# A change to a kernel

A Trainium2 kernel in Tile for eight cores. Each change is traced through the code before it is run; then its result is given, and at the end why.

## The inputs

From the reference program:

~~~python
D_MODEL = 1024
BATCH = 1
SEQ = 512
DEPTH = 1
CHUNK = 64
LEFT_CHUNKS = 8
BAND = LEFT_CHUNKS + 1
EPS = 1e-5
D_FF = 2816
SSD_HEADS = 16
SSD_HEAD_DIM = 64
SSD_INNER = SSD_HEADS * SSD_HEAD_DIM
SSD_GROUPS = 2
SSD_STATE = 128
CONV_WIDTH = 4
CONV_DIM = SSD_INNER + 2 * SSD_GROUPS * SSD_STATE
ATT_HEADS = 8
ATT_HEAD_DIM = 64
ATT_INNER = ATT_HEADS * ATT_HEAD_DIM
MAX_REL = 256
MIX_WIDTH = SSD_INNER + ATT_INNER
PROJ_DIM = SSD_INNER + CONV_DIM + SSD_HEADS + 3 * ATT_INNER
kernel_name = "hybrid_ssd_chunkattn_macaron_block"
_drawn_inputs = setup_float32
def setup_float32(seed: int = 0) -> dict:
    key = jax.random.key(0)
    ks = jax.random.split(key, 24)
    def nrm(k, shape, scale):
        return jax.random.normal(k, shape, jnp.float32) * scale
    def gain(k, n):
        return 1.0 + nrm(k, (DEPTH, n), 0.02)
    u = jax.random.uniform(ks[10], (DEPTH, SSD_HEADS), jnp.float32)
    dt0 = jnp.exp(u * (np.log(0.1) - np.log(0.001)) + np.log(0.001))
    dt_bias = dt0 + jnp.log(-jnp.expm1(-dt0))
    a_log = jnp.log(jax.random.uniform(ks[11], (DEPTH, SSD_HEADS), jnp.float32, 1.0, 16.0))
    return {
        "x": nrm(ks[0], (BATCH, SEQ, D_MODEL), 1.0),
        "ffn1_norm": gain(ks[1], D_MODEL),
        "ffn1_w_gate": nrm(ks[2], (DEPTH, D_MODEL, D_FF), D_MODEL ** -0.5),
        "ffn1_w_up": nrm(ks[3], (DEPTH, D_MODEL, D_FF), D_MODEL ** -0.5),
        "ffn1_w_down": nrm(ks[4], (DEPTH, D_FF, D_MODEL), D_FF ** -0.5),
        "mix_norm": gain(ks[5], D_MODEL),
        "w_in": nrm(ks[6], (DEPTH, D_MODEL, PROJ_DIM), D_MODEL ** -0.5),
        "conv_w": nrm(ks[7], (DEPTH, CONV_WIDTH, CONV_DIM), CONV_WIDTH ** -0.5),
        "conv_b": nrm(ks[8], (DEPTH, CONV_DIM), 0.02),
        "dt_bias": dt_bias,
        "a_log": a_log,
        "d_skip": 1.0 + nrm(ks[12], (DEPTH, SSD_HEADS), 0.1),
        "ssd_norm": gain(ks[13], SSD_INNER),
        "rel_bias": nrm(ks[14], (DEPTH, ATT_HEADS, 2 * MAX_REL + 1), 0.1),
        "w_out": nrm(ks[15], (DEPTH, MIX_WIDTH, D_MODEL), MIX_WIDTH ** -0.5),
        "ffn2_norm": gain(ks[16], D_MODEL),
        "ffn2_w_gate": nrm(ks[17], (DEPTH, D_MODEL, D_FF), D_MODEL ** -0.5),
        "ffn2_w_up": nrm(ks[18], (DEPTH, D_MODEL, D_FF), D_MODEL ** -0.5),
        "ffn2_w_down": nrm(ks[19], (DEPTH, D_FF, D_MODEL), D_FF ** -0.5),
        "final_norm": 1.0 + nrm(ks[20], (D_MODEL,), 0.02),
    }
def setup_float32(seed=0):
    import zlib
    import numpy as np
    out = dict(_drawn_inputs(seed))
    spreads = {}
    factors = {'ffn1_norm': 5.128,
     'mix_norm': 2.827,
     'conv_b': 13.781,
     'ssd_norm': 25.174,
     'rel_bias': 24.893,
     'ffn2_norm': 22.628,
     'final_norm': 25.744,
     'd_skip': 36.316}
    for name, (base, spread) in spreads.items():
        noise = np.random.default_rng([zlib.crc32(name.encode()), seed]).standard_normal(out[name].shape)
        drawn = base * np.exp(spread * noise) if base else spread * noise
        out[name] = __import__('jax').numpy.asarray(drawn.astype(out[name].dtype))
    for name, factor in factors.items():
        out[name] = (out[name] * factor).astype(out[name].dtype)
    return out
def setup_inputs():
    return {k: jnp.asarray(v).astype(jnp.bfloat16) for k, v in setup_float32(0).items()}
~~~

## The kernel

This version passes the check below.

~~~python
from concourse import mybir, bass
BF = mybir.dt.bfloat16
F32 = mybir.dt.float32
ALU = mybir.AluOpType
ACT = mybir.ActivationFunctionType
AX = mybir.AxisListType
D = 1024
SEQ = 512
FF = 2816
FPC = FF // 8
MT = [(0, 128), (128, 128), (256, 96)]
PROJ = 4112
EPS = 1e-5
NEG = -1e30
T, To, C, J, W = 256, 32, 4, 2, 256
ALL8 = [list(range(8))]
def input_shard_spec():
    core = ("core_a", "core_b", "hbm")
    return {
        "ffn1_w_gate": (None, None, core),
        "ffn1_w_down": (None, core, None),
        "ffn1_w_up": (None, None, core),
        "ffn2_w_gate": (None, None, core),
        "ffn2_w_up": (None, None, core),
    }
class K:
    def __init__(self, tc, ins, outs):
        self.tc, self.nc, self.ins, self.out = tc, tc.nc, ins, outs[0]
        self.table = None
    def sb(self, shape, dt, name):
        return self.cp.tile(shape, dt, name=name)
    def masks(self):
        nc = self.nc
        g = nc.gpsimd
        def fill_where(t, n, expr_base, cm, step, op, fill):
            g.affine_select(
                out=t, in_=t, pattern=[[step, n]], compare_op=op, fill=fill, base=expr_base, channel_multiplier=cm
            )
        self.identf = self.sb([128, 128], F32, "identf")
        g.memset(self.identf[:], 0.0)
        fill_where(self.identf[:], 128, 0, 1, -1, ALU.not_equal, 1.0)
        self.ident = self.sb([128, 128], BF, "ident")
        self.flip = self.sb([128, 128], BF, "flip")
        g.memset(self.flip[:], 0.0)
        fill_where(self.flip[:], 128, -127, 1, 1, ALU.not_equal, 1.0)
        self.tri = self.sb([128, 128], F32, "tri")
        g.memset(self.tri[:], 1.0)
        fill_where(self.tri[:], 128, 0, -1, 1, ALU.is_ge, 0.0)
        self.ones = self.sb([128, 128], F32, "ones")
        g.memset(self.ones[:], 1.0)
        self.onesr = self.sb([1, T], BF, "onesr")
        g.memset(self.onesr[:], 1.0)
        self.onesb = self.sb([128, 128], BF, "onesb")
        g.memset(self.onesb[:], 1.0)
        self.ntri = self.sb([128, 128], F32, "ntri")
        g.memset(self.ntri[:], 1.0)
        fill_where(self.ntri[:], 128, -1, 1, -1, ALU.is_ge, 0.0)
        self.maskn = self.sb([128, 128], F32, "maskn")
        g.memset(self.maskn[:], 0.0)
        fill_where(self.maskn[:], 128, 0, -1, 1, ALU.is_ge, NEG)
        self.mhalf = self.sb([128, 1], F32, "mhalf")
        g.memset(self.mhalf[:], -0.5)
        for n_tok in (To,):
            c = self.sb([128, 128], F32, "comb")
            g.memset(c[:], 0.0)
            n = 128 // n_tok
            for k in range(-(n - 1), n):
                fill_where(c[:], 128, k * n_tok, 1, -1, ALU.not_equal, 1.0)
            self.comb = c
    def load_early(self):
        nc, ins = self.nc, self.ins
        sp, ac = nc.sync, nc.scalar
        self.switch("silu_and_others")
        self.spid = spid = sp.partition_id()
        apid = ac.partition_id()
        self.paced = []
        self.wo = self.sb([128, 8, D], BF, "wo")
        self.x64 = self.sb([64, D], BF, "x64")
        sp.dma_start(out=self.x64[0:32, :], in_=ins["x"][0, bass.ds(spid * To, To), :])
        ac.dma_start(out=self.x64[32:64, :], in_=ins["x"][0, bass.ds(T + apid * To, To), :])
        self.nrows = self.sb([32, 128], BF, "nrows")
        self.crows = self.sb([12, 128], BF, "crows")
        self.cbrow = self.sb([1, 384], BF, "cbrow")
        for i, n in enumerate(("ffn1_norm", "mix_norm", "ffn2_norm", "ssd_norm")):
            ac.dma_start(out=self.nrows[8 * i : 8 * i + 8, :], in_=ins[n][0, :].rearrange("(k p) -> k p", p=128))
        self.wgu = [self.sb([128, 2, 4, FPC], BF, f"gu{q}") for q in range(2)]
        self.load_gu("ffn1")
    def load_small(self):
        nc, ins, sp, pid = self.nc, self.ins, self.nc.sync, self.spid
        offs = [pid * 128, 1024 + (pid // 4) * 128, 1280 + (pid // 4) * 128]
        for i, o in enumerate(offs):
            sp.dma_start(out=self.crows[4 * i : 4 + 4 * i, :], in_=ins["conv_w"][0, :, bass.ds(o, 128)])
            sp.dma_start(
                out=self.cbrow[:, 128 * i : 128 * i + 128], in_=ins["conv_b"][0, bass.ds(o, 128)].unsqueeze(0)
            )
        self.hd = self.sb([128, 8], BF, "hd")
        sp.dma_start(out=self.hd[:, 0:2], in_=ins["dt_bias"][0:1, bass.ds(pid * 2, 2)].to_broadcast([128, 2]))
        sp.dma_start(out=self.hd[:, 2:4], in_=ins["a_log"][0:1, bass.ds(pid * 2, 2)].to_broadcast([128, 2]))
        for h in range(2):
            sp.dma_start(
                out=self.hd[h * 64 : (h + 1) * 64, 4:5],
                in_=ins["d_skip"][0:1, bass.ds(pid * 2 + h, 1)].to_broadcast([64, 1]),
            )
        self.er = self.sb([1, 640], BF, "ext_row")
        sp.dma_start(out=self.er[:, 0:384], in_=ins["rel_bias"][0, bass.ds(pid, 1), 129:513])
    def load_toe(self):
        self.toe = self.sb([128, 512], BF, "toe")
        a = self.ext[0:1, 0:512]
        self.nc.gpsimd.dma_start(out=self.toe[:], in_=bass.AP(a.tensor, a.offset, [[1, 128], [1, 512]]))
    def wdma(self, out, in_):
        d = self.nc.sync.dma_start(out=out, in_=in_)
        self.paced.append(d)
        if len(self.paced) > 2:
            self.tc.add_manual_dep(
                d.ins,
                self.paced[-3].ins.name,
                mybir.DependencyInfo(mybir.DependencyClass.Sync, mybir.DependencyReason.DATA),
                reason="pacing",
            )
    def load_gu(self, f):
        for q in range(2):
            for j, n in enumerate(("gate", "up")):
                w = self.ins[f"{f}_w_{n}"][0, q * 512 : (q + 1) * 512, :].rearrange("(k p) c -> p k c", p=128)
                if f == "ffn1":
                    self.paced.append(self.nc.sync.dma_start(out=self.wgu[q][:, j], in_=w))
                else:
                    self.wdma(out=self.wgu[q][:, j], in_=w)
    def load_down1(self):
        self.wd1 = []
        for m, (o, n) in enumerate(MT):
            t = self.sb([n, D], BF, f"wd1{m}")
            self.wdma(out=t[:], in_=self.ins["ffn1_w_down"][0, o : o + n, :])
            self.wd1.append(t)
    def load_down2(self):
        w = self.ins["ffn2_w_down"][0].rearrange("(r f) d -> f r d", r=8)
        self.wd2 = []
        for m, (o, n) in enumerate(MT):
            t = self.sb([n, 8, D], BF, f"wd2{m}")
            for h in range(8):
                self.wdma(out=t[:, h, :], in_=w[o : o + n, h, :])
            self.wd2.append(t)
    def load_win(self):
        sp, p = self.nc.sync, self.spid
        w = self.ins["w_in"][0].rearrange("(k p) c -> p k c", p=128)
        specs = [
            ("vd", [(0, 2576 + 1024 + p * 64, 64), (64, 2560 + p * 2, 2)], 66),
            ("qk", [(0, 2576 + p * 64, 64), (64, 2576 + 512 + p * 64, 64)], 128),
            ("B", [(0, 2048 + (p // 4) * 128, 128)], 128),
            ("C", [(0, 2304 + (p // 4) * 128, 128)], 128),
            ("x", [(0, 1024 + p * 128, 128)], 128),
            ("z", [(0, p * 128, 128)], 128),
        ]
        self.win = {}
        for n, parts, width in specs:
            t = self.sb([128, 8, width], BF, f"win_{n}")
            for o, off, cnt in parts:
                self.wdma(out=t[:, :, o : o + cnt], in_=w[:, :, bass.ds(off, cnt)])
            self.win[n] = t
    def load_late(self):
        ins = self.ins
        self.woa = self.sb([128, 4, D], BF, "woa")
        for r in range(8):
            self.wdma(out=self.wo[:, r, :], in_=ins["w_out"][0, 128 * r : 128 * r + 128, :])
        for r in range(4):
            self.wdma(out=self.woa[:, r, :], in_=ins["w_out"][0, 1024 + 128 * r : 1152 + 128 * r, :])
    def load_final(self):
        self.fnw = self.sb([128, W], BF, "fnw")
        for c in range(C):
            self.wdma(
                out=self.fnw[c * To : (c + 1) * To, :],
                in_=self.ins["final_norm"][c * W : (c + 1) * W].unsqueeze(0).to_broadcast([To, W]),
            )
    def switch(self, name):
        if self.table != name:
            self.nc.scalar.preload_act_table_set(name)
            self.table = name
    def silu(self, *a, **k):
        self.switch("silu_and_others")
        self.nc.scalar.activation(*a, ACT.Silu, **k)
    def tanh(self, out, in_, **k):
        if self.table not in ("silu_and_others", "exp_and_others"):
            self.switch("exp_and_others")
        self.nc.scalar.activation(out, in_, ACT.Tanh, **k)
    def half_silu(self, out, p, scale):
        th = self.wp.tile([128, T], F32, name="th")
        self.tanh(th[:], p, scale=scale)
        self.nc.vector.scalar_tensor_tensor(out, th[:], 1.0, p, ALU.add, ALU.mult)
    def explog(self, out, in_, f, **k):
        if f == ACT.Ln:
            self.switch("natural_log_exp_and_others")
        elif self.table not in ("natural_log_exp_and_others", "exp_and_others"):
            self.switch("exp_and_others")
        self.nc.scalar.activation(out, in_, f, **k)
    def next_sem(self):
        s = self.cc.sems[self.semi]
        self.semi += 1
        return s
    def send(self, dst, src, **pat):
        sem = self.next_sem()
        inc = self.cc.remote_dma_broadcast_einops(dst, src, remote_sem=sem, **pat)
        self.cc.wait_inc(sem, inc, acquire=[dst])
    def gather(self, dst, src):
        self.send(dst[:], src[:], repeat="R p f -> S p R f")
    def scatter(self, dst, src):
        self.send(dst[:], src[:], rearrange="R p S f -> S p R f")
    def rstd(self, ms_psum, n, tag):
        nc = self.nc
        ms = self.wp.tile([128, 1], F32, name=f"ms{tag}")
        nc.vector.tensor_scalar(ms[:n], ms_psum, 1.0 / D, EPS, ALU.mult, ALU.add)
        r = self.wp.tile([128, 1], F32, name=f"rstd{tag}")
        nc.gpsimd.tensor_tensor(r[:n], ms[:n], self.mhalf[:n], ALU.pow)
        return r
    def start(self, gs):
        nc = self.nc
        self.vec = self.sb([128, 44], F32, "vec")
        g = gs[0]
        junk = self.wo[0:64, 0, :]
        ss = self.wp.tile([64, 1], F32, name="ss64")
        nc.scalar.activation(junk, self.x64[:], ACT.Square, accum_out=ss[:])
        px = g.tp()
        for k in range(8):
            nc.tensor.transpose(px[:, k * 64 : (k + 1) * 64], self.x64[:, k * 128 : (k + 1) * 128], self.ident[0:64, 0:64])
        r = self.rstd(ss[:], 64, "s")
        xn = self.wo[0:64, 1, :]
        nc.vector.tensor_scalar(xn, self.x64[:], r[0:64, 0:1], None, ALU.mult)
        pv = gs[1].tp()
        nc.tensor.transpose(pv[:, 0:32], self.nrows[:], self.ident[0:32, 0:32])
        nc.vector.tensor_copy(self.vec[:, 0:32], pv[:, 0:32])
        pt = gs[1].tp()
        for k in range(8):
            nc.tensor.transpose(pt[:, k * 64 : (k + 1) * 64], xn[:, k * 128 : (k + 1) * 128], self.ident[0:64, 0:64])
        def pick(p, i):
            v = p[:, 0:512].rearrange("p (c j t) -> p j c t", c=C, j=J)
            return v[:, :, :, i * To : (i + 1) * To]
        for i, g in enumerate(gs):
            hs = self.xp.tile([128, W], BF, name=f"hs{g.gi}")
            nc.vector.tensor_tensor(hs[:].rearrange("p (j c t) -> p j c t", j=J, c=C), pick(pt, i), g.wcols(0), ALU.mult)
            self.gather(g.ha, hs)
        for i, g in enumerate(gs):
            g.xT = self.xp.tile([128, W], BF, name=f"xT{g.gi}")
            nc.vector.tensor_copy(g.xT[:].rearrange("p (j c t) -> p j c t", j=J, c=C), pick(px, i))
    def prep(self, g):
        nc = self.nc
        pv = g.tp()
        nc.tensor.transpose(pv[:, 0:12], self.crows[:], self.ident[0:12, 0:12])
        nc.vector.tensor_copy(self.vec[:, 32:44], pv[:, 0:12])
        nc.vector.tensor_scalar(self.cbrow[:], self.cbrow[:], 0.5, None, ALU.mult)
        self.cdiag = self.sb([128, 12, 128], BF, "cdiag")
        for i in range(12):
            nc.vector.tensor_scalar(self.cdiag[:, i, :], self.ident[:], self.vec[:, 32 + i : 33 + i], 0.5, ALU.mult, ALU.mult)
        self.dsk = self.sb([128, 1], F32, "dsk")
        nc.vector.tensor_copy(self.dsk[:], self.hd[:, 4:5])
        self.dtb = self.sb([128, 2], F32, "dtb")
        nc.vector.tensor_copy(self.dtb[:], self.hd[:, 0:2])
        er = self.er
        ef = self.sb([1, 1], F32, "ext_last")
        nc.vector.tensor_copy(ef[:], er[:, 383:384])
        nc.vector.tensor_scalar(er[:, 384:640], er[:, 384:640], ef[:, 0:1], None, ALU.add)
        self.ext = nc.dram_tensor("ext_bias", [1, 640], BF)
        nc.gpsimd.dma_start(out=self.ext[:, :], in_=er[:])
    def prep_bias(self, g):
        nc = self.nc
        bb = g.mm()
        for d in range(4):
            nc.tensor.matmul(
                bb[:, (3 - d) * 128 : (4 - d) * 128],
                lhsT=self.toe[:, d * 128 : (d + 1) * 128],
                rhs=self.flip[:],
                start=True,
                stop=True,
            )
        self.bb = self.sb([128, 512], F32, "bb")
        nc.scalar.copy(self.bb[:], bb[:])
        nc.vector.memset(self.bb[0:64, 448:512], NEG)
    def run(self):
        tc, nc = self.tc, self.nc
        E = mybir.EngineType
        with (
            tc.sbuf_pool(name="const", bufs=1) as self.cp,
            tc.sbuf_pool(name="xchg", bufs=1) as self.xp,
            tc.sbuf_pool(name="work", bufs=2) as self.wp,
            tc.psum_pool(name="pmm", bufs=4) as self.pmm,
            tc.psum_pool(name="pone", bufs=1) as self.pone,
        ):
            gs = [Group(self, gi) for gi in range(2)]
            self.semi = 0
            with tc.collective(
                replica_groups=ALL8, shared_outs=[t[:] for g in gs for t in g.shared], sems=24
            ) as self.cc:
                with tc.manual_schedule(engines={E.PE, E.DVE, E.Activation, E.Pool}):
                    self.load_early()
                    self.wrm = self.sb([128, 512], BF, "wrm")
                    nc.vector.memset(self.wrm[:], 0.0)
                    self.masks()
                    nc.vector.tensor_copy(self.ident[:], self.identf[:])
                    for n, shape, dt in (
                        ("dt", [128, 4, 2], F32),
                        ("da", [128, 4, 2], F32),
                        ("v", [128, 4, 2, 64], BF),
                        ("qT", [64, SEQ], BF),
                        ("kT", [64, SEQ], BF),
                        ("BT", [128, SEQ], BF),
                        ("CT", [128, SEQ], BF),
                        ("sT", [128, SEQ], BF),
                        ("xdt", [128, 4, 128], BF),
                    ):
                        setattr(self, n, self.sb(shape, dt, n))
                    self.pre = {n: self.sb([128, 3 + SEQ], BF, f"pre_{n}") for n in "BCx"}
                    self.load_small()
                    self.load_down1()
                    self.load_win()
                    self.start(gs)
                    self.load_late()
                    for n in "BCx":
                        nc.vector.memset(self.pre[n][:, 0:3], 0.0)
                    nc.vector.memset(self.er[:, 384:640], 0.0)
                    A, B = gs
                    self.script(A, B)
    def warm(self, g, n):
        p = g.acc()
        for i in range(n):
            self.nc.tensor.matmul(p[:], lhsT=self.wrm[:, 0:128], rhs=self.wrm[:], start=True, stop=True)
    def script(self, A, B):
        self.warm(A, 9)
        for m in range(3):
            A.up(m)
        B.up(0)
        A.down1(0)
        A.down1(1)
        B.up(1)
        self.prep(A)
        B.up(2)
        self.load_toe()
        A.sum1()
        A.nrm()
        B.down1(0)
        A.nrm2()
        B.down1(1)
        A.nrm3()
        self.load_gu("ffn2")
        self.load_down2()
        self.load_final()
        self.prep_bias(B)
        A.rows()
        self.switch("natural_log_exp_and_others")
        A.vd()
        A.proj("B")
        A.dtc()
        A.qk()
        B.sum1()
        B.nrm()
        A.proj("C")
        A.proj("x")
        B.nrm2()
        A.cum()
        B.nrm3()
        A.scores(0)
        A.decay()
        A.scores(1)
        A.conv("B", 1)
        A.conv("C", 2)
        A.conv("x", 0)
        A.z()
        self.switch("natural_log_exp_and_others")
        B.rows()
        B.vd()
        A.cb(0)
        B.proj("B")
        A.pv(0)
        B.qk()
        A.xtok()
        A.cb(1)
        B.dtc()
        A.pv(1)
        A.yd()
        A.yout()
        A.att()
        B.proj("C")
        B.cum()
        B.proj("x")
        A.oy()
        B.decay()
        A.oa()
        B.scores(0)
        A.o3()
        B.scores(1)
        A.o4()
        self.switch("silu_and_others")
        B.conv("B", 1)
        B.conv("C", 2)
        B.conv("x", 0)
        B.pv(0)
        B.z()
        B.pv(1)
        B.cb(0)
        A.up(0, True)
        B.cb(1)
        B.att()
        B.xtok()
        B.cb(2)
        B.cb(3)
        B.yd()
        B.yout()
        A.up(1, True)
        B.oa()
        A.up(2, True)
        B.oy()
        A.down2(0)
        B.o3()
        A.down2(1)
        B.o4()
        A.down2(2)
        A.x3()
        B.up(0, True)
        A.f1()
        B.up(1, True)
        A.f2()
        B.up(2, True)
        A.store()
        B.down2(0)
        B.down2(1)
        B.down2(2)
        B.x3()
        B.f1()
        B.f2()
        B.store()
class Group:
    def __init__(self, k, gi):
        self.k, self.nc, self.gi = k, k.nc, gi
        self.xa = None
        self.t0 = gi * T
        self.tt0 = gi * 2
        self.cols = slice(gi * T, gi * T + T)
        x = lambda shape, n: k.xp.tile(shape, BF, name=f"{n}{gi}")
        self.ha = x([128, 8, W], "ha")
        self.pr = [x([128, 8, 4 * To], f"pr{h}_") for h in range(2)]
        self.gr = [x([n, 8, To], f"gr{m}_") for m, (o, n) in enumerate(MT)]
        self.ar = x([128, 8, To], "ar")
        self.yr = x([128, 8, To], "yr")
        self.shared = [self.ha, *self.pr, *self.gr, self.ar, self.yr]
    def mm(self):
        return self.k.pmm.tile([128, 512], F32, name="mm")
    def acc(self):
        return self.k.pone.tile([128, 512], F32, name=f"acc{self.gi}")
    def tp(self):
        return self.k.pone.tile([128, 1024], BF, name=f"tp{self.gi}")
    def xt(self, shape, dt, name):
        return self.k.xp.tile(shape, dt, name=f"{name}{self.gi}")
    def w(self, shape, dt, name):
        return self.k.wp.tile(shape, dt, name=name)
    def wcols(self, o):
        v = self.k.vec[:, o : o + 8].rearrange("p (c j) -> p j c", c=C)
        return v.unsqueeze(3).to_broadcast([128, J, C, To])
    def kts(self):
        for j in range(J):
            for c in range(C):
                o = (j * C + c) * To
                yield c * J + j, self.ha[:, :, o : o + To]
    def up(self, m, second=False):
        k, nc = self.k, self.nc
        o, n = MT[m]
        p = self.mm()
        for which in range(2):
            for i, (kt, rhs) in enumerate(self.kts()):
                nc.tensor.matmul(
                    p[:n, which * T : (which + 1) * T],
                    lhsT=k.wgu[kt // 4][:, which, kt % 4, o : o + n],
                    rhs=rhs,
                    start=(i == 0),
                    stop=(i == 7),
                )
        s = self.w([128, T], BF, "silu")
        k.silu(s[:n], p[:n, 0:T])
        gt = self.xt([n, 8, To], BF, f"gt{m}_")
        nc.vector.tensor_tensor(gt[:].rearrange("p s t -> p (s t)"), s[:n], p[:n, T : 2 * T], ALU.mult)
        if m == 0:
            self.gt = []
        self.gt.append(gt)
        if second:
            k.scatter(self.gr[m], gt)
    def down1(self, half):
        k, nc = self.k, self.nc
        order = [c * J + j for j in range(J) for c in range(C)]
        pt = k.xp.tile([128, 8, 4, To], BF, name=f"part{half}")
        for pair in range(2):
            ps = self.mm()
            for i in range(2):
                kt = order[4 * half + 2 * pair + i]
                for m in range(3):
                    nc.tensor.matmul(
                        ps[:, i * T : (i + 1) * T],
                        lhsT=k.wd1[m][:, kt * 128 : (kt + 1) * 128],
                        rhs=self.gt[m][:].rearrange("p s t -> p (s t)"),
                        start=(m == 0),
                        stop=(m == 2),
                    )
            dst = pt[:, :, 2 * pair : 2 * pair + 2, :].rearrange("p s k t -> p k s t")
            src = ps[:, 0 : 2 * T].rearrange("p (k s t) -> p k s t", k=2, s=8)
            if pair == 0:
                nc.vector.tensor_copy(dst, src)
            else:
                nc.scalar.copy(dst, src)
        k.send(self.pr[half][:], pt[:].rearrange("p s k t -> p s (k t)"), rearrange="R p S f -> S p R f")
    def sum1(self):
        k, nc = self.k, self.nc
        self.x1T = self.xt([128, W], F32, "x1T")
        sm = self.mm()
        for half in range(2):
            cs = slice(half * 128, (half + 1) * 128)
            for r in range(8):
                nc.tensor.matmul(sm[:, cs], lhsT=k.ident[:], rhs=self.pr[half][:, r, :], start=(r == 0), stop=(r == 7))
        nc.vector.scalar_tensor_tensor(self.x1T[:], sm[:, 0:W], 0.5, self.xT[:], ALU.mult, ALU.add)
    def nrm(self):
        nc = self.nc
        self.sq = self.w([128, 8, To], BF, "nsq")
        nc.scalar.activation(self.sq[:].rearrange("p k t -> p (k t)"), self.x1T[:], ACT.Square)
        self.xw = self.w([128, J, C, To], BF, "xw")
        v = self.x1T[:].rearrange("p (j c t) -> p j c t", j=J, c=C)
        nc.vector.tensor_tensor(self.xw[:], v, self.wcols(8), ALU.mult)
    def nrm2(self):
        k, nc = self.k, self.nc
        p = self.mm()
        for i in range(8):
            nc.tensor.matmul(p[0:To, 0:1], lhsT=self.sq[:, i, :], rhs=k.onesb[:, 0:1], start=(i == 0), stop=(i == 7))
        r = k.rstd(p[0:To, 0:1], To, "n")
        self.dgn = self.w([To, To], F32, "ndg")
        nc.vector.tensor_scalar(self.dgn[:], k.identf[0:To, 0:To], r[0:To, 0:1], None, ALU.mult)
    def nrm3(self):
        k, nc = self.k, self.nc
        r = self.mm()
        nc.tensor.matmul(r[:, 0:To], lhsT=k.ones[0:To, :], rhs=self.dgn[:], start=True, stop=True)
        hs = self.xt([128, W], BF, "hs")
        nc.vector.tensor_tensor(
            hs[:].rearrange("p (k t) -> p k t", k=8),
            self.xw[:].rearrange("p j c t -> p (j c) t"),
            r[:, 0:To].unsqueeze(1).to_broadcast([128, 8, To]),
            ALU.mult,
        )
        k.gather(self.ha, hs)
    def rows(self):
        k, nc = self.k, self.nc
        p = self.mm()
        for j in range(J):
            nc.tensor.transpose(p[:, j * 128 : (j + 1) * 128], self.x1T[:, j * 128 : (j + 1) * 128], k.identf[:])
        self.x1 = self.xt([128, W], F32, "x1")
        nc.scalar.copy(self.x1[:], p[:, 0:W])
    def project(self, n):
        p = self.mm()
        for i, (kt, rhs) in enumerate(self.kts()):
            self.nc.tensor.matmul(p[:, 0:T], lhsT=self.k.win[n][:, kt, :], rhs=rhs, start=(i == 0), stop=(i == 7))
        return p
    def vd(self):
        k, nc, tt = self.k, self.nc, self.tt0
        p = self.mm()
        for i in range(2):
            for n, (kt, rhs) in enumerate(self.kts()):
                for c in range(C):
                    nc.tensor.matmul(
                        p[c * To : (c + 1) * To, i * 66 : (i + 1) * 66],
                        lhsT=rhs[:, i * C + c, :],
                        rhs=k.win["vd"][:, kt, :],
                        start=(n == 0),
                        stop=(n == 7),
                        skip_group_check=True,
                    )
        self.pvd = p[:, 0:132].rearrange("p (n c) -> p n c", c=66)
    def dtc(self):
        k, nc, tt, pv = self.k, self.nc, self.tt0, self.pvd
        if self.gi == 0:
            k.an = k.sb([128, 2], F32, "an")
            k.explog(k.an[:], k.hd[:, 2:4], ACT.Exp)
            nc.vector.tensor_scalar(k.an[:], k.an[:], -1.0, None, ALU.mult)
        sh = [128, 2, 2]
        bc = lambda t: t[:].unsqueeze(1).to_broadcast(sh)
        u, ab, ex, ln, mx = (self.w(sh, F32, n) for n in ("dt_u", "dt_ab", "dt_ex", "dt_ln", "dt_mx"))
        self.dt = k.dt[:, tt : tt + 2, :]
        da = k.da[:, tt : tt + 2, :]
        nc.vector.tensor_tensor(u[:], pv[:, :, 64:66], bc(k.dtb), ALU.add)
        nc.vector.scalar_tensor_tensor(ab[:], u[:], -1.0, u[:], ALU.mult, ALU.max)
        k.explog(ex[:], ab[:], ACT.Exp, scale=-1.0)
        k.explog(ln[:], ex[:], ACT.Ln, bias=1.0)
        nc.vector.tensor_scalar(mx[:], u[:], 0.0, None, ALU.max)
        nc.vector.tensor_copy(k.v[:, tt : tt + 2], pv[:, :, 0:64].unsqueeze(2).to_broadcast([128, 2, 2, 64]))
        nc.vector.tensor_tensor(self.dt, mx[:], ln[:], ALU.add)
        nc.vector.tensor_tensor(da, self.dt, bc(k.an), ALU.mult)
        self.dab = self.w([128, 2, 2, 128], F32, "dab")
        nc.vector.tensor_copy(self.dab[:], da.unsqueeze(3).to_broadcast([128, 2, 2, 128]))
    def qk(self):
        k, nc = self.k, self.nc
        p = self.project("qk")
        nc.scalar.mul(k.qT[:, self.cols], p[0:64, 0:T], 0.125)
        nc.scalar.copy(k.kT[:, self.cols], p[64:128, 0:T])
    def cum(self):
        k, nc, tt = self.k, self.nc, self.tt0
        pc = self.mm()
        for st in range(tt + 2):
            js = range(tt, st + 1) if st >= tt else range(st, tt)
            edge = k.tri if st >= tt else k.ntri
            for j in js:
                nc.tensor.matmul(
                    pc[:, 2 * st : 2 * st + 2],
                    lhsT=(edge if j == st else k.ones)[:],
                    rhs=k.da[:, j, :],
                    start=(j == js[0]),
                    stop=(j == js[-1]),
                )
        self.nb = self.w([128, 4, 2], F32, "nb")
        pv = pc[:, 0:8].rearrange("p (n h) -> p n h", h=2)
        if tt:
            nc.vector.tensor_copy(self.nb[:, 0:tt], pv[:, 0:tt])
        nc.vector.tensor_scalar(self.nb[:, tt : tt + 2], pv[:, tt : tt + 2], -1.0, None, ALU.mult)
        pr = self.acc()
        for h in range(2):
            for i in range(2):
                for j in range(i + 1):
                    nc.tensor.matmul(
                        pr[:, h * T + i * 128 : h * T + (i + 1) * 128],
                        lhsT=self.dab[:, j, h, :],
                        rhs=(k.tri if j == i else k.ones)[:],
                        start=(j == 0),
                        stop=(j == i),
                    )
        self.prh = pr[:].rearrange("p (h l) -> p h l", h=2)
    def decay(self):
        k, nc, tt = self.k, self.nc, self.tt0
        dg = self.w([128, 2, 2, 128], F32, "dg")
        for i in range(2):
            nc.vector.tensor_tensor(
                dg[:, :, i, :],
                self.prh[:, :, i * 128 : (i + 1) * 128],
                k.maskn[:].unsqueeze(1).to_broadcast([128, 2, 128]),
                ALU.add,
            )
        self.E = []
        for st in range(tt + 2):
            l0 = max(0, (st - tt) * 128)
            N = T - l0
            e = self.w([128, 2, N], BF, f"E{st}")
            for h in range(2):
                bias = self.nb[:, st, h : h + 1]
                d = 0
                if st >= tt:
                    d = 128
                    k.explog(e[:, h, 0:128], dg[:, h, st - tt, :], ACT.Exp, bias=bias)
                if N > d:
                    k.explog(e[:, h, d:N], self.prh[:, h, l0 + d : T], ACT.Exp, bias=bias)
            self.E.append((e, l0, N))
    def scores(self, i):
        k, nc = self.k, self.nc
        qt = self.tt0 + i
        N = (qt + 1) * 128
        sc = self.mm()
        nc.tensor.matmul(sc[:, :N], lhsT=k.qT[:, qt * 128 : (qt + 1) * 128], rhs=k.kT[:, 0:N], start=True, stop=True)
        s = self.w([128, 512], F32, "att_s")
        mx = self.w([128, 1], F32, "att_mx")
        nc.vector.tensor_tensor(s[:, :N], sc[:, :N], k.bb[:, 512 - N : 512], ALU.add)
        nc.vector.tensor_reduce(mx[:], s[:, :N], axis=AX.X, op=ALU.max, negate=True)
        pr = self.w([128, 512], BF, "att_p")
        sm = self.w([128, 1], F32, "att_sum")
        k.explog(pr[:, :N], s[:, :N], ACT.Exp, bias=mx[:, 0:1], accum_out=sm[:])
        if i == 0:
            self.at = []
        self.at.append((pr, sm))
    def pv(self, i):
        k, nc = self.k, self.nc
        qt = self.tt0 + i
        N = (qt + 1) * 128
        pr, sm = self.at[i]
        rc = self.w([128, 1], F32, "att_rc")
        nc.vector.reciprocal(rc[:], sm[:])
        nc.vector.tensor_scalar(pr[:, :N], pr[:, :N], rc[:, 0:1], None, ALU.mult)
        pt = self.tp()
        for j in range(qt + 1):
            nc.tensor.transpose(pt[:, j * 128 : (j + 1) * 128], pr[:, j * 128 : (j + 1) * 128], k.ident[:])
        pT = self.w([128, 512], BF, "att_pT")
        nc.vector.tensor_copy(pT[:, :N], pt[:, :N])
        self.at[i] = pT
    def att(self):
        k, nc = self.k, self.nc
        po = self.acc()
        for i in range(2):
            qt = self.tt0 + i
            for j in range(qt + 1):
                nc.tensor.matmul(
                    po[:, i * 128 : (i + 1) * 128],
                    lhsT=k.v[:, j].rearrange("p e d -> p (e d)"),
                    rhs=self.at[i][:, j * 128 : (j + 1) * 128],
                    start=(j == 0),
                    stop=(j == qt),
                )
        at = self.xt([128, 8, To], BF, "at")
        nc.scalar.copy(at[:].rearrange("p s t -> p (s t)"), po[:, 0:T])
        k.scatter(self.ar, at)
    def proj(self, n):
        p = self.project(n)
        dst = self.k.pre[n][:, 3 + self.t0 : 3 + self.t0 + T]
        if n == "C":
            self.nc.vector.tensor_copy(dst, p[:, 0:T])
        else:
            self.nc.scalar.copy(dst, p[:, 0:T])
    def conv(self, n, ci):
        k, nc = self.k, self.nc
        q = self.mm()
        for i in range(4):
            nc.tensor.matmul(
                q[:, 0:T],
                lhsT=k.cdiag[:, 4 * ci + i, :],
                rhs=k.pre[n][:, self.t0 + i : self.t0 + i + T],
                start=(i == 0),
                stop=False,
            )
        nc.tensor.matmul(
            q[:, 0:T], lhsT=k.cbrow[:, ci * 128 : ci * 128 + 128], rhs=k.onesr[:], start=False, stop=True
        )
        dst = {"B": k.BT, "C": k.CT, "x": k.sT}[n]
        k.half_silu(dst[:, self.cols], q[:, 0:T], 1.0)
    def z(self):
        p = self.project("z")
        self.zs = self.w([128, T], BF, "zs")
        self.k.half_silu(self.zs[:], p[:, 0:T], 0.5)
    def xtok(self):
        k, nc, tt = self.k, self.nc, self.tt0
        pt = self.tp()
        for i in range(2):
            o = self.t0 + i * 128
            nc.tensor.transpose(pt[:, i * 128 : (i + 1) * 128], k.sT[:, o : o + 128], k.ident[:])
        nc.vector.tensor_tensor(
            k.xdt[:, tt : tt + 2].rearrange("p n (h d) -> p n h d", h=2),
            pt[:, 0:T].rearrange("p (n h d) -> p n h d", n=2, h=2),
            self.dt.unsqueeze(3).to_broadcast([128, 2, 2, 64]),
            ALU.mult,
        )
    def cb(self, st):
        k, nc = self.k, self.nc
        e, l0, N = self.E[st]
        p = self.mm()
        nc.tensor.matmul(
            p[:, :N],
            lhsT=k.BT[:, st * 128 : (st + 1) * 128],
            rhs=k.CT[:, self.t0 + l0 : self.t0 + T],
            start=True,
            stop=True,
        )
        nc.vector.tensor_tensor(e[:], e[:], p[:, :N].unsqueeze(1).to_broadcast([128, 2, N]), ALU.mult)
    def yd(self):
        k, nc = self.k, self.nc
        self.py = self.acc()
        for st, (m, l0, N) in enumerate(self.E):
            for h in range(2):
                nc.tensor.matmul(
                    self.py[h * 64 : (h + 1) * 64, l0:T],
                    lhsT=k.xdt[:, st, h * 64 : (h + 1) * 64],
                    rhs=m[:, h, :],
                    start=(st == 0),
                    stop=True,
                    skip_group_check=True,
                )
    def yout(self):
        k, nc = self.k, self.nc
        y = self.w([128, T], BF, "y")
        nc.vector.scalar_tensor_tensor(y[:], k.sT[:, self.cols], k.dsk[:, 0:1], self.py[:, 0:T], ALU.mult, ALU.add)
        yz = self.xt([128, 8, To], BF, "yz")
        nc.vector.scalar_tensor_tensor(yz[:].rearrange("p s t -> p (s t)"), y[:], 0.5, self.zs[:], ALU.mult, ALU.mult)
        k.scatter(self.yr, yz)
    def quads(self, acc, lhsT, rhs, first, last):
        for c in range(C):
            self.nc.tensor.matmul(
                acc[c * To : (c + 1) * To, 0 : rhs(c).shape[-1]],
                lhsT=lhsT,
                rhs=rhs(c),
                start=first,
                stop=last,
                skip_group_check=True,
            )
    def oy(self):
        k, nc = self.k, self.nc
        sq = self.w([128, 8, To], BF, "sq")
        nc.vector.tensor_tensor(sq[:], self.yr[:], self.yr[:], ALU.mult)
        yw = self.w([128, 8, To], BF, "yw")
        nc.vector.tensor_tensor(yw[:], self.yr[:], k.vec[:, 24:32].unsqueeze(2).to_broadcast([128, 8, To]), ALU.mult)
        ss = self.mm()
        for r in range(8):
            self.quads(ss, sq[:, r, :], lambda c: k.onesb[:, 0:1], r == 0, r == 7)
        rs = k.rstd(ss[:, 0:1], 128, "y")
        py = self.acc()
        for r in range(8):
            self.quads(py, yw[:, r, :], lambda c: k.wo[:, r, c * W : (c + 1) * W], r == 0, r == 7)
        src, dst = self.part()
        nc.vector.scalar_tensor_tensor(dst[:], py[:, :W], rs[:, 0:1], src[:], ALU.mult, ALU.add)
        if dst is not self.xa:
            self.stat(dst)
    def oa(self):
        k, nc = self.k, self.nc
        ap = self.w([128, 4, To], BF, "ap")
        for e in range(2):
            rows = slice(64 * e, 64 * e + 64)
            nc.vector.tensor_copy(ap[rows], self.ar[rows].rearrange("p (i e) t -> p e i t", e=2)[:, e])
        pa = self.acc()
        for i in range(4):
            self.quads(pa, ap[:, i, :], lambda c: k.woa[:, i, c * W : (c + 1) * W], i == 0, i == 3)
        src, dst = self.part()
        nc.vector.tensor_tensor(dst[:], pa[:, :W], src[:], ALU.add)
        if dst is not self.xa:
            self.stat(dst)
    def part(self):
        if self.xa is None:
            self.xa = self.w([128, W], F32, "xa")
            return self.x1, self.xa
        self.x2 = self.xt([128, W], F32, "x2")
        return self.xa, self.x2
    def stat(self, x):
        junk = self.w([128, W], BF, "junk")
        self.ss = self.w([128, 1], F32, "ss")
        self.nc.scalar.activation(junk[:], x[:], ACT.Square, accum_out=self.ss[:])
    def stat2(self, tag):
        p = self.mm()
        self.nc.tensor.matmul(p[:, 0:1], lhsT=self.k.comb[:], rhs=self.ss[:], start=True, stop=True)
        return self.k.rstd(p[:, 0:1], 128, tag)
    def o3(self):
        r = self.stat2("o")
        self.xn = self.w([128, W], BF, "xn")
        self.nc.vector.tensor_scalar(self.xn[:], self.x2[:], r[:, 0:1], None, ALU.mult)
    def o4(self):
        k, nc = self.k, self.nc
        pt = self.tp()
        for j in range(J):
            nc.tensor.transpose(pt[:, j * 128 : (j + 1) * 128], self.xn[:, j * 128 : (j + 1) * 128], k.ident[:])
        hs = self.xt([128, W], BF, "hs")
        nc.vector.tensor_tensor(
            hs[:].rearrange("p (j c t) -> p j c t", j=J, c=C),
            pt[:, 0:W].rearrange("p (j c t) -> p j c t", j=J, c=C),
            self.wcols(16),
            ALU.mult,
        )
        k.gather(self.ha, hs)
    def down2(self, m):
        k = self.k
        if m == 0:
            self.a2 = self.acc()
        for r in range(8):
            self.quads(
                self.a2,
                self.gr[m][:, r, :],
                lambda c: k.wd2[m][:, r, c * W : (c + 1) * W],
                m == 0 and r == 0,
                m == 2 and r == 7,
            )
    def x3(self):
        self.x3t = self.xt([128, W], F32, "x1")
        self.nc.vector.scalar_tensor_tensor(self.x3t[:], self.a2[:, :W], 0.5, self.x2[:], ALU.mult, ALU.add)
        self.stat(self.x3t)
    def f1(self):
        self.rf = self.stat2("f")
    def f2(self):
        fo = self.xt([128, W], BF, "fo")
        self.nc.vector.scalar_tensor_tensor(fo[:], self.x3t[:], self.rf[:, 0:1], self.k.fnw[:], ALU.mult, ALU.mult)
        self.k.gather(self.ha, fo)
    def store(self):
        k = self.k
        o = k.out[0, self.t0 : self.t0 + T, :].rearrange("(r t) d -> t r d", t=To)
        for c in range(C):
            (k.nc.sync if c % 2 == 0 or self.gi == 0 else k.nc.scalar).dma_start(
                out=o[:, :, c * W : (c + 1) * W], in_=self.ha[c * To : (c + 1) * To, :, :]
            )
def kernel(tc, ins, outs):
    K(tc, ins, outs).run()
~~~

## The check

Each version is built for the chip and then run in the instruction-level simulator with its race detector on. The run must end, and the outputs must be finite and agree with the reference within bounds. A version can fail by a data race, a semaphore race, a deadlock, NaN or inf, wrong values, a read of memory that it has not written, or a refusal by the build. The simulator fills memory that was never written with NaN and refuses most reads of bytes that still belong to an earlier tile. Tile gives a tile its slot at its first write; tiles of one tag take their slots in the order in which the code first writes them, while other ready work may be reordered; a deadlock over slots is found when the kernel is built.

## Change 1, to the kernel above

~~~diff
--- before.py
+++ after.py
@@ -217,9 +217,6 @@
         junk = self.wo[0:64, 0, :]
         ss = self.wp.tile([64, 1], F32, name="ss64")
         nc.scalar.activation(junk, self.x64[:], ACT.Square, accum_out=ss[:])
-        px = g.tp()
-        for k in range(8):
-            nc.tensor.transpose(px[:, k * 64 : (k + 1) * 64], self.x64[:, k * 128 : (k + 1) * 128], self.ident[0:64, 0:64])
         r = self.rstd(ss[:], 64, "s")
         xn = self.wo[0:64, 1, :]
         nc.vector.tensor_scalar(xn, self.x64[:], r[0:64, 0:1], None, ALU.mult)
@@ -236,6 +233,9 @@
             hs = self.xp.tile([128, W], BF, name=f"hs{g.gi}")
             nc.vector.tensor_tensor(hs[:].rearrange("p (j c t) -> p j c t", j=J, c=C), pick(pt, i), g.wcols(0), ALU.mult)
             self.gather(g.ha, hs)
+        px = g.tp()
+        for k in range(8):
+            nc.tensor.transpose(px[:, k * 64 : (k + 1) * 64], self.x64[:, k * 128 : (k + 1) * 128], self.ident[0:64, 0:64])
         for i, g in enumerate(gs):
             g.xT = self.xp.tile([128, W], BF, name=f"xT{g.gi}")
             nc.vector.tensor_copy(g.xT[:].rearrange("p (j c t) -> p j c t", j=J, c=C), pick(px, i))
@@ -316,12 +316,12 @@
                     nc.vector.memset(self.er[:, 384:640], 0.0)
                     A, B = gs
                     self.script(A, B)
-    def warm(self, g, n):
-        p = g.acc()
+    def warm(self, n):
         for i in range(n):
-            self.nc.tensor.matmul(p[:], lhsT=self.wrm[:, 0:128], rhs=self.wrm[:], start=True, stop=True)
+            self.nc.tensor.matmul(self.wps[:], lhsT=self.wrm[:, 0:128], rhs=self.wrm[:], start=True, stop=True)
     def script(self, A, B):
-        self.warm(A, 9)
+        self.wps = self.pone.tile([128, 512], F32, name="wps")
+        self.warm(9)
         for m in range(3):
             A.up(m)
         B.up(0)
@@ -342,6 +342,7 @@
         self.load_final()
         self.prep_bias(B)
         A.rows()
+        self.warm(6)
         self.switch("natural_log_exp_and_others")
         A.vd()
         A.proj("B")
@@ -356,13 +357,16 @@
         B.nrm3()
         A.scores(0)
         A.decay()
+        self.warm(6)
         A.scores(1)
         A.conv("B", 1)
         A.conv("C", 2)
         A.conv("x", 0)
+        self.warm(3)
         A.z()
         self.switch("natural_log_exp_and_others")
         B.rows()
+        self.warm(8)
         B.vd()
         A.cb(0)
         B.proj("B")
@@ -371,39 +375,42 @@
         A.xtok()
         A.cb(1)
         B.dtc()
+        B.proj("C")
         A.pv(1)
         A.yd()
         A.yout()
         A.att()
-        B.proj("C")
+        B.proj("x")
         B.cum()
-        B.proj("x")
+        B.decay()
         A.oy()
-        B.decay()
         A.oa()
         B.scores(0)
         A.o3()
+        self.warm(4)
         B.scores(1)
         A.o4()
         self.switch("silu_and_others")
         B.conv("B", 1)
         B.conv("C", 2)
         B.conv("x", 0)
+        self.warm(6)
         B.pv(0)
         B.z()
+        A.up(0, True)
         B.pv(1)
         B.cb(0)
-        A.up(0, True)
         B.cb(1)
         B.att()
         B.xtok()
         B.cb(2)
         B.cb(3)
+        A.up(1, True)
         B.yd()
         B.yout()
-        A.up(1, True)
         B.oa()
         A.up(2, True)
+        self.warm(6)
         B.oy()
         A.down2(0)
         B.o3()
@@ -443,7 +450,7 @@
     def acc(self):
         return self.k.pone.tile([128, 512], F32, name=f"acc{self.gi}")
     def tp(self):
-        return self.k.pone.tile([128, 1024], BF, name=f"tp{self.gi}")
+        return self.k.pone.tile([128, 1024], BF, name="tp")
     def xt(self, shape, dt, name):
         return self.k.xp.tile(shape, dt, name=f"{name}{self.gi}")
     def w(self, shape, dt, name):
~~~

### Trace

1. The diff, in its order.
 - `start`, first hunk: removes `px = g.tp()` and its eight transposes of `x64` from before `rstd`.
 - `start`, second hunk: puts the same lines after the loop that makes `hs` and calls `gather`. This touches tag tp, tile `px`, and the name `g`.
 - `warm`: loses its group argument and writes `self.wps` instead of a fresh `acc0`.
 - `script` head: allocates `wps` [128, 512] F32 in `pone`, a new tag, and calls `self.warm(9)`.
 - Script: further `warm` calls of 6, 6, 3, 8, 4, 6 and 6 matmuls.
 - Script: `B.proj("C")` moves ahead of `A.pv(1)`; `B.proj("x")` ahead of `B.cum`; `B.decay` ahead of `A.oy`.
 - Script: `A.up(0, True)` moves ahead of `B.pv(1)`; `A.up(1, True)` ahead of `B.yd`.
 - `tp`: the tag changes from tp0/tp1 to one tag "tp", `bufs=1`.

2. PSUM space. Tag mm has 4 slots of 512 F32, which is 2 KiB or one bank each. In `pone` the tags were acc0, acc1, tp0 and tp1; they are now acc0, acc1, tp and wps. A tp tile is 1024 × 2 = 2048 bytes, also one bank. The total is 4 + 4 = 8 banks, and the Trainium skill gives eight per partition. It fits exactly, with the bank saved from tp spent on wps.

3. The single tp slot in `start`. First writes come in the order pv, pt, px. `pv` is read by `tensor_copy(self.vec[:, 0:32], pv[:, 0:32])`, issued before the `pt` transposes. `pt` is read by two `tensor_tensor` calls (i = 0 and 1), both issued before the `px` transposes. `px` is read by the two `xT` copies. Had px stayed in its old place, it would hold the slot until the `xT` copies, which follow pt's readers; pt could then never get the slot. The move of px removes that cycle: each tile's last reader is issued before the next tile's first write.

4. Which `g` does `px = g.tp()` see? After `for i, g in enumerate(gs)` it is `gs[1]`, where it used to be `gs[0]`. The tag no longer contains `gi`, so both give the same slot. The earlier line `g = gs[0]` has no remaining use before the loop rebinds it. The shape still covers `px[:, 0:512]`.

5. Do px's operands survive the move? The transposes read `x64` and `ident`. `x64` is written by the two loads in `load_early` and by nothing later. The scratch in `wo` (`junk`, `xn`) is not an operand of px, so `load_late` overwriting `wo` does not concern it. `xT` is first needed by `sum1`, far later.

6. Could the gathers between pt's readers and px block? The engine on which `wait_inc` waits is not printed. A gather needs only `hs` from every core, and neither `hs` depends on px. Even if the wait held PE or DVE, every core would already have issued what the gather needs, or reach it next. No cycle goes through px.

7. Remaining tp users: `prep`, `pv`, `xtok`, `o4`. Each allocates, writes by transposes, and reads with one DVE instruction inside the same method; `prep` reads through `tensor_copy(self.vec[:, 32:44], pv[:, 0:12])`. So no tp tile of one group is live while the script calls the other's method. For the sequence A.pv(0), A.xtok, A.pv(1), each DVE read precedes the next transposes in program order. The price is serialisation only.

8. `wps`. First write: `warm(9)`, matmul 0, operands `wrm` (memset to 0.0 in `run`) and `wps`, all 512 columns, `start=True`. Middle and last calls do the same. Nothing reads the tile. All writers are on one engine, and the Trainium skill states that matmuls start and complete in program order. Each `first_mm` clears bits only in wps's own bank, because the zero region is that bank, so open groups such as `pvd` elsewhere are untouched. A matmul of 128 × 128 by 128 × 512 bf16 into one bank is legal. Its removal from acc0 leaves `A.cum` as the first user of that tag.

9. acc tags. acc0: cum/decay, yd/yout, att, oy, oa, down2/x3. acc1: B.cum/B.decay, B.att, B.yd/B.yout, B.oa, B.oy, B.down2/x3. `B.decay` now directly follows `B.cum`, and `prh` is still held when read. Each tile's reader is issued before the next first write of its tag.

10. mm slots. The long holder is `pvd`. From `B.vd` to `B.dtc` the order is A.cb(0), B.proj("B"), B.qk, A.cb(1): unchanged, each evacuated in its own method. The moved `B.proj("C")` comes after `B.dtc`, so pvd has already been consumed. No method leaves more than one mm pending.

11. Moved projections. `B.proj("C")` writes `pre["C"]` columns 3 + 256 = 259 to 514. `A.conv` reads i = 0: 0–255, i = 3: 3–258. They are disjoint, and A.conv is earlier besides. `B.ha` comes from `B.nrm3`, which is before all of this. `B.conv("x", 0)` and `B.conv("C", 2)` still follow their projections.

12. `B.decay` before `A.oy`. It needs `B.nb` and `prh` from `B.cum`. Tags E0 and E1 have two slots: A's pair, finished with by `A.yd`, and B's. The tracked table is natural_log_exp from the switch after `A.z`, which `explog` accepts for Exp; the silu switch is still after `A.o4`. `B.scores` is also before that switch.

13. `A.up(0, True)` before `B.pv(1)`: it reads `A.ha` from `A.o4`, with the acquire on `ha`. Could a peer's `A.o4` gather overwrite `ha` while this core still projects from it? `A.oy` needs every core's `yr`, sent after `A.yout`, which needs `zs` and `A.yd`; all A projections precede those on PE. That chain is unmoved. `gt0_0` reuses a slot whose readers, in `A.down1`, are long past. The silu tile has two slots.

14. Semaphores. Sends: start 2, down1 4, nrm3 2, att 2, yout 2, o4 2, second up 6, f2 2, total 22 of 24, each with its own index. The index order shifts with the script identically on all cores. Moving the gr0 scatter ahead of the `B.att` scatter adds no dependency of A.up on B.

15. Weighing. No fault was found. The riskiest change is one tp slot serving three tiles in `start`; it is closed by px's transposes standing after both `pick(pt, i)` reads. The full eight banks come next, closed by the count in step 2. The forecast is that the version should pass.

Verdict before the run: it passes the check (chance of passing: 92 in 100).

### Result

The version passed the check.

## Why change 1 passed

A near version deadlocked:

~~~text
concourse.bass_interp.DeadlockException: Deadlock detected!
Tile tp_270 (needed by I-271, InstMatmult from kernel.py::227) is waiting for a slot of tag 'tp' (without tag= or offset=, a tile's tag is its name) of pool 'pone' (bufs=1); all of that tag's slots are held by tp_256.
If the tiles on a line above must be live at the same time, raise bufs= for their tag or give some of them another tag.
Core 0, ins I-272, InstTensorCopy from kernel.py::228 deadlocked waiting for instruction I-271, InstMatmult from kernel.py::227 to complete in instruction I-272
[cut]
~~~

From that version to this one:

~~~diff
--- before.py
+++ after.py
@@ -218,7 +218,4 @@
         ss = self.wp.tile([64, 1], F32, name="ss64")
         nc.scalar.activation(junk, self.x64[:], ACT.Square, accum_out=ss[:])
-        px = g.tp()
-        for k in range(8):
-            nc.tensor.transpose(px[:, k * 64 : (k + 1) * 64], self.x64[:, k * 128 : (k + 1) * 128], self.ident[0:64, 0:64])
         r = self.rstd(ss[:], 64, "s")
         xn = self.wo[0:64, 1, :]
@@ -237,4 +234,7 @@
             nc.vector.tensor_tensor(hs[:].rearrange("p (j c t) -> p j c t", j=J, c=C), pick(pt, i), g.wcols(0), ALU.mult)
             self.gather(g.ha, hs)
+        px = g.tp()
+        for k in range(8):
+            nc.tensor.transpose(px[:, k * 64 : (k + 1) * 64], self.x64[:, k * 128 : (k + 1) * 128], self.ident[0:64, 0:64])
         for i, g in enumerate(gs):
             g.xT = self.xp.tile([128, W], BF, name=f"xT{g.gi}")
~~~

The change gives every `tp()` tile one tag, `name="tp"`, in pool `pone` with `bufs=1`, so at most one such tile can be live. The place where that could break is `start`, which makes three of them. In this version the order of first writes is `pv`, `pt`, `px`. The reader of `pv`, `tensor_copy(self.vec[:, 0:32], pv[:, 0:32])`, precedes pt's transposes, and both `pick(pt, i)` reads precede `px = g.tp()`. Each tile's last reader is therefore issued before the next tile's first write.

The near version differs only in where px stands: ahead of `rstd`. There px took the slot, and its readers, the `pick(px, i)` copies, come on DVE after pv's copy. The next transpose, `pv`'s, needed the slot; pv's copy on DVE waited for that transpose; the copies that would free px stood behind it. The message shows this: `tp_270` waits for the slot held by `tp_256`, and the `InstTensorCopy` I-272 waits for the matmul I-271. That the two tiles are pv and px is read from the order of the code, since the message prints no variable names. The rule comes from the message: tiles of one tag that must be live together need more slots, or some of them another tag.

The trace in hindsight. Step 3 decided it: it saw that the single tag forces the move of px. One detail there is true but does not name the first tile to starve: "pt could then never get the slot". Had px kept its place, the first tile to starve is `pv`, whose transpose and `tensor_copy` come before `pt`; the message's waiting pair, a matmul and a tensor copy, fits that. Step 6 left open which engine holds `wait_inc`; by default it holds none, and later accesses to the acquired buffer wait. Step 14 names the wrong send: the gr0 scatter in `A.up(0, True)` already stood ahead of the `B.att` scatter before the change, and the send that moved is the gr1 scatter in `A.up(1, True)`, now ahead of the one in `B.yout`; its count of 22 sends stands. The pass settles the slots for this order of code; it does not settle anything about the chip.

To carry over. When tiles that had separate tags are merged into one tag with a single slot, list their first writes in code order and check that each tile's last reader is issued before the next tile's first write.
